# A change to a kernel

A Trainium2 kernel in Tile. Each change is traced through the code before it is run; then its result is given, and at the end why.

## The inputs

From the reference program:

~~~python
D_MODEL = 1024
BATCH = 1
SEQ = 128
DEPTH = 1
DEC_BATCH = 1
DEC_SEQ = 1024
PAST_LEN = 128
GRID_W = 64
GLA_HEADS = 4
GLA_DK = D_MODEL // 16
GLA_DV = D_MODEL // 8
GLA_LOWRANK = 16
GLA_GATE_NORM = 16.0
HGRN_HEADS = 4
HGRN_EXPAND = D_MODEL // 8
HGRN_DV = D_MODEL // 8
GLA_KW = GLA_HEADS * GLA_DK
GLA_VW = GLA_HEADS * GLA_DV
HGRN_KW = HGRN_HEADS * HGRN_EXPAND
HGRN_VW = HGRN_HEADS * HGRN_DV
IN_SIZES = (GLA_KW, GLA_KW, GLA_VW, GLA_VW, 2 * GLA_LOWRANK, HGRN_KW, 2 * HGRN_KW, HGRN_VW, HGRN_VW)
IN_WIDTH = GLA_KW * 2 + GLA_VW * 2 + 2 * GLA_LOWRANK + HGRN_KW * 3 + HGRN_VW * 2
FFN_HIDDEN = ((8 * D_MODEL // 3 + 127) // 128) * 128
CONV_W = 3
CHUNK = 16
EPS = 1e-6
kernel_name = 'hybrid_gla_hgrn2_diffusion_step'
_drawn_inputs = setup_inputs
def setup_inputs(seed: int = 0) -> dict:
    key = jax.random.key(seed)
    ks = jax.random.split(key, 24)
    n = lambda i, shape: jax.random.normal(ks[i], shape, jnp.float32)
    return {
        'x_prompt': n(0, (BATCH, SEQ, D_MODEL)),
        'x_sample': n(1, (DEC_BATCH, DEC_SEQ, D_MODEL)),
        'state_gla': 0.5 * n(2, (DEC_BATCH, DEPTH, 2, GLA_HEADS, GLA_DK, GLA_DV)),
        'state_hgrn': 0.5 * n(3, (DEC_BATCH, DEPTH, 2, HGRN_HEADS, HGRN_EXPAND, HGRN_DV)),
        'c': n(4, (DEC_BATCH, D_MODEL)),
        'c_ctx': n(5, (D_MODEL,)),
        'w_ada': 0.5 * D_MODEL ** -0.5 * n(6, (DEPTH, D_MODEL, 6 * D_MODEL)),
        'b_ada': 0.02 * n(7, (DEPTH, 6 * D_MODEL)),
        'norm1': 1.0 + 0.02 * n(8, (DEPTH, D_MODEL)),
        'norm2': 1.0 + 0.02 * n(9, (DEPTH, D_MODEL)),
        'w_in': D_MODEL ** -0.5 * n(10, (DEPTH, D_MODEL, IN_WIDTH)),
        'w_gla_up': GLA_LOWRANK ** -0.5 * n(11, (DEPTH, 2, GLA_LOWRANK, GLA_KW)),
        'b_gla': 0.1 * n(12, (DEPTH, 2, GLA_KW)),
        'hgrn_lb': 0.5 * n(13, (DEPTH + 1, 2, HGRN_KW)),
        'gla_norm': 1.0 + 0.02 * n(14, (DEPTH, GLA_DV)),
        'hgrn_norm': 1.0 + 0.02 * n(15, (DEPTH, HGRN_DV)),
        'w_out': D_MODEL ** -0.5 * n(16, (DEPTH, D_MODEL, D_MODEL)),
        'w_ffn_up': D_MODEL ** -0.5 * n(17, (DEPTH, D_MODEL, 2 * FFN_HIDDEN)),
        'ffn_conv': (CONV_W * CONV_W) ** -0.5 * n(18, (DEPTH, CONV_W, CONV_W, 2 * FFN_HIDDEN)),
        'b_ffn_conv': 0.02 * n(19, (DEPTH, 2 * FFN_HIDDEN)),
        'w_ffn_down': FFN_HIDDEN ** -0.5 * n(20, (DEPTH, FFN_HIDDEN, D_MODEL)),
        'final_norm': 1.0 + 0.02 * n(21, (D_MODEL,)),
    }
def setup_inputs(seed=0):
    import zlib
    import numpy as np
    out = dict(_drawn_inputs(seed))
    spreads = {}
    factors = {'state_gla': 8.0,
     'state_hgrn': 7.513,
     'norm2': 8.0,
     'gla_norm': 8.0,
     'hgrn_norm': 8.0,
     'b_ffn_conv': 8.0,
     'final_norm': 2.749}
    for name, (base, spread) in spreads.items():
        noise = np.random.default_rng([zlib.crc32(name.encode()), seed]).standard_normal(out[name].shape)
        drawn = base * np.exp(spread * noise) if base else spread * noise
        out[name] = __import__('jax').numpy.asarray(drawn.astype(out[name].dtype))
    for name, factor in factors.items():
        out[name] = (out[name] * factor).astype(out[name].dtype)
    return out
~~~

## The kernel

This version passes the check below. Parts that the changes do not touch are left out, as marked.

~~~python
from contextlib import ExitStack, nullcontext
from itertools import chain
import concourse.bass as bass
import concourse.tile as tile
from concourse import mybir
from concourse._compat import with_exitstack
F32 = mybir.dt.float32
F32R = mybir.dt.float32r
BF16 = mybir.dt.bfloat16
U8 = mybir.dt.uint8
AF = mybir.ActivationFunctionType
ALU = mybir.AluOpType
PSUM = bass.MemoryType.PSUM
DRAM = bass.MemoryType.DRAM
P = 128
D = 1024
NS = 1024
NT = 1152
NTILE = 9
KT = 8
BL = 384
NHID = 22
NPAIR = 11
# ... lines 24 to 29 stand in the diff
EPS = 1e-6
def aps(t, off, dims, p0=0, p1=P):
    b = t[p0:p1, off : off + 1]
    return bass.AP(b.tensor, b.offset, [list(b.ap[0])] + [list(d) for d in dims])
def flat(t):
    n = len(t.shape)
    if n == 2:
        return t
    names = " ".join("abcdef"[: n - 1])
    return t.rearrange(f"p {names} -> p ({names})")
@with_exitstack
def kernel_body(ctx: ExitStack, tc: tile.TileContext, ins, outs, stop=None):
    nc = tc.nc
    y_prompt, y_sample, new_gla, new_hgrn = outs
    def pool(stack, name, bufs, space=None, side=None):
        kw = {} if space is None else {"space": space}
        if side is not None:
            kw["side"] = side
        return stack.enter_context(tc.tile_pool(name=name, bufs=bufs, reuse_waits="tile", **kw))
    mm = nc.tensor.matmul
    anchor = {}
    def after(key):
        return tc.issue_after(anchor[key].ins) if key in anchor else nullcontext()
# ... lines 53 to 61 left out
    low_masks = mixc.tile([P, NLOW, LB], U8, name="low_masks")
# ... lines 63 to 67 left out
    scr_merged = [[dram.tile([P, 2, 2, BL], F32, name=f"scr_m{p}_{b}") for b in range(3)] for p in range(4)]
# ... lines 69 to 79 left out
    slots = {"w": [wpa], "raw": [rawp], "n": 0, "fixed": None, "raws": [], "hold": False, "held": []}
# ... lines 81 to 83 left out
    def next_raw():
        slots["raws"].append(slots["raws"].pop(0))
        return slots["raws"][-1]
    def load_w(srcs, shape, eng):
        if slots["fixed"]:
            raw = next_raw()
            hi, lo = slots["fixed"].pop(0)
            slots["fixed"].append((hi, lo))
        else:
            wp = turn("w")
            raw = turn("raw").tile([P] + shape, F32, name="raw", tag="raw")
            hi = wp["h"].tile([P] + shape, F32R, name="wh", tag="wh")
            lo = wp["l"].tile([P] + shape, F32R, name="wl", tag="wl")
        if isinstance(srcs, (list, tuple)):
            n = shape[-1] // len(srcs)
            for i, src in enumerate(srcs):
                anchor["load"] = nc.sync.dma_start(raw[..., i * n : (i + 1) * n], src)
        else:
            anchor["load"] = nc.sync.dma_start(raw, srcs)
        def split():
            nc.scalar.activation(hi, raw, AF.Copy)
            split_lo(eng, lo, raw, hi)
        if slots["hold"]:
            slots["held"].append(split)
# ... lines 108 to 141 left out
    def seq_cols(c):
        seq.append((1, lambda: w_cols(w_in, c, nc.gpsimd)))
    def seq_wide(c):
        seq.append((2, lambda: w_wide(w_in, [c], nc.gpsimd)))
    stored = set()
    def seq_w_out(*fs):
        for f in fs:
            stored.add(len(seq))
            seq.append((1, lambda f=f: split_w_out(f)))
# ... lines 151 to 177 left out
    seq.append((1, held_cols))
    n_in = len(seq)
    for f in (0, 1, 2, 7):
        seq.append((1, lambda f=f: reload_w_out(f)))
    seq.append((1, lambda: reload_w_out(0)))
# ... lines 183 to 198 left out
    def seq_product(p):
        for j in range(NPAIR):
            seq.append((1, lambda j=j: load_pair(p, j)))
    for p in (1, 2, 6):
        seq_product(p)
    seq.append((0, lambda: split_prompt()))
    for f in range(NHID):
        seq.append((1, lambda f=f: w_rows(w_down, f, nc.vector)))
# ... lines 207 to 209 left out
    def prefetch_w(limit=99):
        slots = 0
        k = pos["used"]
        while k < pos["end"] and slots + seq[k][0] <= min(limit, pos["slots"]):
            slots += seq[k][0]
            if k >= pos["issued"]:
                pos["got"].append(seq[k][1]())
# ... lines 217 to 222 left out
            prefetch_w()
        pos["used"] += 1
        return pos["got"][pos["used"] - 1]
    def next_ws(n):
        prefetch_w()
        pos["used"] += n
        return pos["got"][pos["used"] - n : pos["used"]]
    es_ps1 = ExitStack()
    ps_mm = pool(es_ps1, "ps_mm", 2, PSUM)
    ps_lv = pool(es_ps1, "ps_lv", 2, PSUM)
    ps_x = pool(es_ps1, "ps_x", 1, PSUM)
    ps_o = pool(es_ps1, "ps_o", 2, PSUM)
    ps_a = pool(es_ps1, "ps_a", 1, PSUM)
    es_h = ExitStack()
    hp = pool(es_h, "h1", 48, side="right")
    es1 = ExitStack()
    pjp = pool(es1, "pj", 13)
    es0 = ExitStack()
    rowp = pool(es0, "rows", 1)
    wap_ = pool(es0, "wa", 12)
    xp = pool(es0, "x", 3)
    tp = pool(es0, "t", 7)
    crow = rowp.tile([16, P], F32, name="crow")
    nc.sync.dma_start(crow[0:8, :], ins["c_ctx"].rearrange("(k p) -> k p", p=P))
    nc.sync.dma_start(crow[8:16, :], ins["c"].rearrange("o (k p) -> (o k) p", p=P))
    nc.sync.dma_start(ident, ins["ident"])
    modr = {}
    def load_bias(gi, g):
        nc.vector.memset(modr[g], 0.0)
        t = modr[g][:, :]
        pitch = list(t.ap[0])[0]
        for v in range(2):
            dst = bass.AP(t.tensor, t.offset + v * pitch, [[32 * pitch, 4], [1, 512]])
# ... lines 256 to 264 left out
    def ada_mm(ps, piece, kt, js):
        for i, j in enumerate(js):
            mm(
                ps[32 * j : 32 * j + 32, :],
# ... lines 269 to 275 left out
    def ada_finish(g, ps):
        nc.vector.tensor_tensor(modr[g], ps, modr[g], op=ALU.add)
# ... lines 278 to 304 left out
    def rstd_of(sq_pool, x, tag, junk=None):
        if junk is None:
# ... lines 307 to 310 left out
        anchor["pow"] = nc.gpsimd.tensor_tensor(st[:, 1:2], st[:, 0:1], mhalf[:, 0:1], op=ALU.pow)
# ... lines 312 to 326 left out
    for i in range(2):
        ps = (ps_a, ps_mm)[i].tile([2 * 32, 512], F32, name="ada", tag=("ada", "mm")[i])
        psA.append(ps)
        for kt in range(KT):
# ... lines 331 to 334 left out
            for j in range(2):
                mm(
                    ps[32 * j : 32 * j + 32, :],
# ... lines 338 to 390 left out
    def modulate(g, xns, s, b, hi, lo, psum, tpool, lo_eng, each=None, t_act=(), kts=range(KT)):
        for kt in kts:
# ... lines 393 to 397 left out
            parts = [(0, BL, 1)] if g < 2 else [(0, 2 * P, 1), (2 * P, BL, 0)]
            for c0, c1, v in parts:
                if kt in t_act:
                    nc.scalar.activation(
                        t[:, c0:c1], pt[:, c0:c1], AF.Identity, scale=s(kt, v), bias=b(kt, v)
                    )
                    continue
# ... lines 405 to 408 left out
            for (c0, c1, hp_), (_, _, lp_) in zip(h_, l_):
                nc.scalar.activation(hp_, t[:, c0:c1], AF.Copy)
                split_lo(lo_eng[kt % len(lo_eng)], lp_, t[:, c0:c1], hp_)
            if each is not None:
                each(kt, t)
    h1h = [[hp.tile([P, BL], F32R, name=f"h1h{k}", tag="h") for _ in range(3)] for k in range(KT)]
    h1l = [[hp.tile([P, BL], F32R, name=f"h1l{k}", tag="h") for _ in range(3)] for k in range(KT)]
    def proj_d(w, b):
        hi, lo = w
        ps = ps_mm.tile([P, BL], F32, name="mm", tag="mm")
        n = 0
        for kt in range(KT):
            for a, h in ((hi, h1h), (hi, h1l), (lo, h1h)):
                mm(ps, a[:, kt, :], h[kt][b], start=(n == 0), stop=(n == 23))
                n += 1
        return ps
    def new_pj(nm):
        return pjp.tile([P, BL], F32, name=nm, tag="pj")
    def evac(ps, nm, scale=1.0):
        t = new_pj(nm)
        nc.scalar.activation(t, ps, AF.Copy, scale=scale)
        return t
    first_q, first_k = {}, {}
    for g in (2, 1, 0):
# ... lines 433 to 436 left out
        plr = ps_mm.tile([P, BL], F32, name="mm", tag="mm")
        parts_lr = []
        def lr_part(kt, t):
            parts_lr.append((kt, t))
# ... lines 441 to 443 left out
            while parts_lr:
                kt, t = parts_lr.pop()
                j = kt % 4
                with tc.issue_after(last.ins) if last is not None else nullcontext():
                    last = mm(
# ... lines 449 to 455 left out
        for i in range(2):
            if g == 2 and i == 1:
                ada_first(1)
            modulate(
# ... lines 460 to 465 left out
                ((ps_o, "o"), (ps_lv, "lv")),
# ... lines 467 to 473 left out
        nc.scalar.activation(lrs, plr, AF.Copy)
# ... lines 475 to 483 left out
            first_k[1] = evac(proj_d(wk, 1), "kj")
            first_q[0] = evac(proj_d(wq, 0), "qj", 0.125)
            first_k[0] = evac(proj_d(wk, 0), "kj")
    mraw = wap_.tile([P, 7, P], F32, name="mraw", tag="wa")
    nc.sync.dma_start(mraw, ins["masks"])
    nc.vector.tensor_copy(masks, mraw)
    for j in range(0, P, LB):
        nc.vector.tensor_copy(low_masks[j : j + LB], mraw[j : j + LB, 0:NLOW, j : j + LB])
    es0.close()
    s2 = const.tile([P, KT, 2], F32, name="s2")
    b2 = const.tile([P, KT, 2], F32, name="b2")
    gate1, conv_c, last_head, w_late, again = {}, [], [], {}, {}
    vp = pool(es1, "v", 4)
# ... lines 497 to 506 stand in the diff
    ORDER = (2, 1, 0)
    T_ORDER = (6, 7, 8, 3, 4, 5, 0, 1, 2)
    def proj_d_steps(w, b, done):
        hi, lo = w
        ps = ps_mm.tile([P, BL], F32, name="mm", tag="mm")
        n = 0
        for kt in range(KT):
            for a, h in ((hi, h1h), (hi, h1l), (lo, h1h)):
                anchor["fill"] = mm(ps, a[:, kt, :], h[kt][b], start=(n == 0), stop=(n == 23))
                n += 1
            if kt == KT - 1:
                done(ps)
            yield 3 * BL
    def proj_t_steps(w, t, done):
        ps = ps_mm.tile([P, 2 * P], F32, name="mm", tag="mm")
        ts_ = slice(t % 3 * P, (t % 3 + 1) * P)
        n = 0
        for kt in range(KT):
            hi, lo = w[kt // 4]
            for h, a in ((h1h, hi), (h1h, lo), (h1l, hi)):
                anchor["fill"] = mm(
                    ps, h[kt][t // 3][:, ts_], a[:, kt % 4, :], start=(n == 0), stop=(n == 23)
                )
                n += 1
            if kt == KT - 1:
                done(ps)
            yield 3 * 2 * P
    def cols_steps(into, nm, scale=1.0):
        w = next_w()
        for b in ORDER:
            def done(ps, b=b):
                into[b] = evac(ps, nm, scale)
            yield from proj_d_steps(w, b, done)
    def v_steps(into):
        w = next_w()
        vs = [vp.tile([P, NTILE, P], F32, name="v", tag="v") for _ in range(2)]
        into.extend(vs)
        for t in T_ORDER:
            def done(ps, t=t):
                for i in range(2):
                    nc.scalar.activation(vs[i][:, t, :], ps[:, i * P : (i + 1) * P], AF.Copy)
            yield from proj_t_steps(w, t, done)
    def g_steps(into, norm_col):
        w = next_w()
        for b in range(3):
            def done(ps, b=b):
                g = new_pj("g")
                with after("exp"):
                    anchor["sigmoid"] = nc.scalar.activation(g, ps, AF.Sigmoid)
                nc.vector.scalar_tensor_tensor(
                    g, ps, vcol[:, norm_col : norm_col + 1], g, op0=ALU.mult, op1=ALU.mult
                )
                into[b] = g
            yield from proj_d_steps(w, b, done)
    D_COLS, V_COLS = 9 * KT * BL, 3 * NTILE * KT * 2 * P
# ... lines 562 to 564 left out
    for n in range(6):
        u = Group()
        u.gla = n < 2
        u.hd = n - 2
        u.tau = n
        u.heads = [(0, 64), (64, P)] if u.gla else [(0, P)]
        u.q, u.k, u.f, u.bb = {}, {}, {}, {}
        u.v, u.g = [], [{} for _ in u.heads]
        u.tot, u.res, u.stf, u.stb = {}, {}, {}, {}
        groups.append(u)
# ... lines 575 to 578 left out
    def fill_steps():
        early = []
        for f in range(2):
            early.append(qp.tile([P, 2, BL], F32R, name="me", tag="Q"))
# ... lines 583 to 586 left out
        conv_c.append(late.tile([P, 396], F32, name="convc"))
# ... lines 588 to 613 left out
        with tc.issue_after(held.ins):
            ws[2] = next_w()
        nc.sync.dma_start(wos[4].bitcast(F32), scr_wo[4])
        ms.append(load_merged(0, 3))
        ws.update({f: (t[:, 0, :], t[:, 1, :]) for f, t in wos.items()})
# ... lines 619 to 628 left out
        for b in range(2):
            if b == 1:
                ms = [load_merged(b, p) for p in range(4)]
            for i in range(3):
                t = 3 * b + i
                xs = flat(vp.tile([P, NTILE, P], F32, name="v", tag="v"))
# ... lines 635 to 637 left out
                for half, f in FIRST if t == 0 else [(half, f) for half in range(2) for f in range(7)]:
                    cs = slice(half * 512, (half + 1) * 512)
                    if f == 0:
                        pss[half] = ps_mm.tile([P, 512], F32, name="mm", tag="mm")
                    ps = pss[half]
                    for n, (a, wi) in enumerate(((0, 0), (0, 1), (1, 0))):
                        lhs = early[f][:, a, ts_] if b == 0 and f < 2 else ms[f // 2][:, f % 2, a, ts_]
                        anchor["fill"] = mm(ps, lhs, ws[f][wi][:, cs], start=(f + n == 0), stop=(f == 6 and n == 2))
                    if f == 6:
                        e = evp.tile([P, 512], F32, name="ev", tag="ev")
                        nc.vector.tensor_tensor(e, ps, gate[:, cs], op=ALU.mult)
                        nc.vector.tensor_tensor(e, e, xs[:, cs], op=ALU.add)
                        nc.gpsimd.dma_start(scr_pre[t][:, cs], e)
                    yield 3 * 512
                if t == 0:
                    cv = ins["ffn_conv"].rearrange("o a b (k p) -> (o a b k) p", p=P)
                    cr = flat(vp.tile([P, NTILE, P], F32, name="v", tag="v"))
# ... lines 655 to 662 left out
                if t == 4:
                    pos["end"] = n_in + 4
                    w_late.update({f: ws[f] for f in range(1, 7)})
# ... lines 666 to 668 left out
    parts = [(v_steps, (groups[0].v,), V_COLS)]
    pairs = {}
    def part_cols(into, nm, scale=1.0):
        parts.append((cols_steps, (into, nm, scale), D_COLS))
    def part_v(into):
        parts.append((v_steps, (into,), V_COLS))
    def part_g(n):
        u = groups[n]
        for i in range(len(u.heads)):
            parts.append((g_steps, (u.g[i], col["gla_norm" if u.gla else "hgrn_norm"]), D_COLS))
# ... lines 679 to 691 left out
    parts.append((fill_steps, (), FILL_COLS))
    def all_steps():
        for fn, args, _ in parts:
            yield from fn(*args)
    GOALS = [0] + [c * D_COLS for c in (5.5, 11.5, 18.1, 23.7, 28.6)] + [30 * D_COLS + FILL_COLS - REST_COLS]
    wupp = pool(es1, "wup", 1)
    def start_group(u):
        if u.gla:
# ... lines 700 to 708 left out
        for d, st, c in ((0, u.stf, 0), (1, u.stb, 7)):
            st[c] = stp.tile([P, P], F32, name="st", tag="st")
            nc.sync.dma_start(st[c], src[d])
    def gates(u, b):
        fb = fbp.tile([P, 2, BL], F32, name="fb", tag="fb")
        k = kp.tile([P, 2, BL], F32, name="k", tag="k")
        if u.gla:
# ... lines 716 to 718 left out
            for d in range(2):
                ps = ps_o.tile([P, BL], F32, name="o", tag="o")
                mm(ps, u.wup[:, d, :], lrs, start=True, stop=True)
                bc = vcol[:, col["b_gla"] + 2 * d + u.tau : col["b_gla"] + 2 * d + u.tau + 1]
                first = nc.scalar.activation(k[:, d, :], ps, AF.Abs, bias=bc)
                pss.append(ps)
                bcs.append(bc)
            with tc.issue_after(first.ins), after("sigmoid"):
                ld = nc.scalar.preload_act_table_set("natural_log_exp_and_others")
            with tc.issue_after(ld.ins):
                for d in range(2):
                    a = k[:, d, :]
                    f = fb[:, 1 - d, :]
                    nc.scalar.activation(a, a, AF.Exp, scale=-1.0)
# ... lines 733 to 735 left out
                    anchor["exp"] = nc.scalar.activation(f, f, AF.Exp, scale=1.0 / 16.0)
            nc.scalar.activation(k[:, 0, :], u.k[b], AF.Copy)
            nc.vector.tensor_copy(k[:, 1, :], u.k[b])
            return fb, k, u.k[b]
        for i, src in ((1, u.f[b]), (0, u.bb[b])):
# ... lines 741 to 743 left out
            with after("exp"):
                nc.scalar.activation(fb[:, i, :], src, AF.Sigmoid)
                nc.scalar.activation(k[:, dd, :], src, AF.Sigmoid, scale=-1.0)
            nc.vector.tensor_scalar(fb[:, i, :], fb[:, i, :], oc, lc, op0=ALU.mult, op1=ALU.add)
            nc.vector.tensor_scalar(k[:, dd, :], k[:, dd, :], oc, None, op0=ALU.mult)
        k0 = flat(sp.tile([P, 3, P], F32, name="k0", tag="S"))
        nc.gpsimd.tensor_tensor(k0, k[:, 0, :], k[:, 1, :], op=ALU.add)
        return fb, k, k0
    def levels(u, b, fb, k, k0):
        q = u.q[b]
        Q = qp.tile([P, 2, BL], F32, name="Q", tag="Q")
        Qf_, kf_, ff_ = flat(Q), flat(k), flat(fb)
        nc.vector.tensor_tensor(Q, fb, q.unsqueeze(1).to_broadcast([P, 2, BL]), op=ALU.mult)
        S = [sp.tile([P, 3, P], F32, name="S", tag="S") for _ in u.heads]
        SL = [S_[:, :, 0:LB] for S_ in S]
        u.res[b] = (S, Q)
        def halves(lev):
# ... lines 761 to 767 stand in the diff
            return t
        def update(lev):
            h, NB = halves(lev)
            mix = [[BL + h, 2], [2 * h, NB], [1, h]]
            qm = aps(Qf_, 0, mix)
            nc.vector.tensor_tensor(qm, qm, aps(ff_, 2 * h - 1, [[BL - h, 2], [2 * h, NB], [0, h]]), op=ALU.mult)
            km = aps(kf_, 0, mix)
            nc.vector.tensor_tensor(
                km, km, aps(ff_, BL + 2 * h - 1, [[-(BL + h), 2], [2 * h, NB], [0, h]]), op=ALU.mult
            )
            t2 = aps(ff_, 2 * h - 1, [[BL, 2], [2 * h, NB]])
            nc.vector.tensor_tensor(t2, t2, aps(ff_, h - 1, [[BL, 2], [2 * h, NB]]), op=ALU.mult)
        def queries(lev, src, i, j, r0, r1):
            c = i * P + j * LB
            if lev < NLOW:
                h = 1 << max(lev, 0)
                if src is not Q:
                    return src[r0:r1, c : c + LB]
                return aps(Qf_, c, [[2 * h, LB // (2 * h)], [BL + h, 2], [1, h]], r0, r1)
            w = LB << (lev - NLOW)
            o = 1 - j * LB // w % 2
            c = i * P + j * LB // (2 * w) * 2 * w + o * w
            return (src[r0:r1, o] if src is Q else src[r0:r1])[:, c : c + w]
        def burst(*parts):
            widths = [LB << max(lev - NLOW, 0) for lev, _, _ in parts]
            pss = [ps_lv.tile([P, 3 * sum(widths)], F32, name="lv", tag="lv") for _ in u.heads]
            strips, at = [], 0
            for w in widths:
                strips.append([ps[:, at : at + 3 * w].rearrange("p (i n) -> p i n", i=3) for ps in pss])
                at += 3 * w
            last = anchor.get("paced")
            with tc.high_priority(offset=BURST_AHEAD):
                for (lev, keys, src), got in zip(parts[::-1], strips[::-1]):
                    for i in range(3):
                        for j in range(P // LB):
                            js = slice(j * LB, (j + 1) * LB)
                            for ps, (r0, r1) in zip(got, u.heads):
                                with tc.issue_after(last.ins) if last is not None else nullcontext():
                                    last = mm(
                                        ps[js, i, :],
                                        keys[r0:r1, i * P + j * LB : i * P + (j + 1) * LB],
                                        queries(lev, src, i, j, r0, r1),
                                        start=True,
                                        stop=True,
                                        skip_group_check=True,
                                    )
            return strips, last
        def keep(lev, strip):
            for S_, SL_, ps in zip(S, SL, strip):
                if lev < NLOW:
                    nc.vector.copy_predicated(SL_, low_masks[:, lev : lev + 1, :].to_broadcast([P, 3, LB]), ps)
                    continue
                w = LB << (lev - NLOW)
                n = P // w
                nc.vector.copy_predicated(
                    S_.rearrange("p i (j n) -> p i j n", j=n),
# ... lines 824 to 854 stand in the diff
        for i in (2, 1, 0):
            c = 3 * b + i
            need = [d for d in range(2) if not (d == 0 and c == 7) and not (d == 1 and c == 0)]
            yield "keys", 0
            pku = ps_x.tile([P, 4, P], F32, name="x", tag="x")
            pk, pu = pku[:, 0:2, :], pku[:, 2:4, :]
            for d in need:
                nc.tensor.transpose(pk[:, d, :], k[:, d, i * P : (i + 1) * P], ident)
            kts = ktp.tile([P, 2, P], F32, name="kt", tag="kt")
            d0, d1 = need[0], need[-1] + 1
            nc.scalar.activation(kts[:, d0:d1, :], pk[:, d0:d1, :], AF.Copy)
            yield "product", 0
            for d in need:
                for v, (r0, r1) in zip(u.v, u.heads):
                    anchor["mm"] = mm(pu[r0:r1, d, :], kts[:, d, r0:r1], v[:, c, :], start=True, stop=True, skip_group_check=True)
            if c == 8:
                for d in range(2):
                    o = stp.tile([P, P], F32, name="st", tag="st")
                    nc.scalar.activation(o, pu[:, d, :], AF.Copy)
                    nc.gpsimd.dma_start(u.new(d), o)
            else:
                if 0 in need:
                    u.stf[c + 1] = stp.tile([P, P], F32, name="st", tag="st")
                    nc.scalar.activation(u.stf[c + 1], pu[:, 0, :], AF.Copy)
                if 1 in need:
                    u.stb[c - 1] = stp.tile([P, P], F32, name="st", tag="st")
# ... lines 881 to 893 left out
    def out_first(u, i, b):
        r0, r1 = u.heads[i]
        S, Q = u.res[b][0][i], u.res[b][1]
        po = ps_o.tile([P, 3, P], F32, name="o", tag="o")
        for j in range(3):
# ... lines 899 to 901 left out
            anchor["mm"] = mm(o, S[:, j, :], u.v[i][:, c, :], start=True, stop=(c == 8))
            if c < 8:
                mm(o, Q[r0:r1, 1, cs], u.stf[c][r0:r1, :], start=False, stop=False)
                anchor["mm"] = mm(o, Q[r0:r1, 0, cs], u.stb[c][r0:r1, :], start=False, stop=True)
        return out_norm(u, po)
    def out_norm(u, po):
        on = (pjp if u is groups[5] else op_).tile([P, 3, P], F32, name="on", tag="pj" if u is groups[5] else "on")
# ... lines 909 to 913 left out
        for j in range(3):
            nc.scalar.activation(on[:, j, :], po[:, j, :], AF.Copy, scale=ss[:, 1, j : j + 1])
        return on
    def out_inter(u, b):
        Q = u.res[b][1]
        pos_ = [ps_o.tile([P, 3, P], F32, name="o", tag="o") for _ in u.heads]
        for j in range(2 if b == 2 else 3):
            c = 3 * b + j
            for d, st in ((1, u.stf[c]), (0, u.stb[c])):
                for po, (r0, r1) in zip(pos_, u.heads):
                    anchor["mm"] = mm(
                        po[:, j, :],
                        Q[r0:r1, d, j * P : (j + 1) * P],
# ... lines 927 to 932 left out
    def out_scores(u, b, pos_):
        for S_, v, po in zip(u.res[b][0], u.v, pos_):
            for j in range(3):
                anchor["mm"] = mm(
                    po[:, j, :], S_[:, j, :], v[:, 3 * b + j, :], start=False, stop=(j == 2), skip_group_check=True
# ... lines 938 to 940 left out
    def out_second(u, i, b, on):
# ... lines 942 to 944 left out
        rs = flat(on)
        nc.vector.tensor_tensor(rs, pt, u.g[i][b], op=ALU.mult)
        if u is groups[5]:
            nc.scalar.activation(last_head[b][:, 0, :], rs, AF.Copy)
            split_lo(nc.vector, last_head[b][:, 1, :], rs, last_head[b][:, 0, :])
            return
        if u is groups[2] or u is groups[4]:
            hi = flat(vp.tile([P, NTILE, P], F32R, name="hi", tag="v"))[:, 0:BL]
# ... lines 953 to 955 left out
        nc.scalar.activation(hi, rs, AF.Copy)
        split_lo(nc.vector, lo, rs, hi)
        f = 2 * u.tau + i if u.gla else 4 + u.hd
        for j, part in enumerate((hi, lo)):
            nc.gpsimd.dma_start(scr_merged[f // 2][b][:, f % 2, j, :], part.bitcast(F32))
        merged_done.add((f, b))
    def out_steps(u):
        if u.gla:
            for b, (first, second) in enumerate(((7, 9), (10, 12), (15, 17)) if u.tau == 0 else ((9, 11), (12, 14), (15, 17))):
                yield "half", first
                pos_ = out_inter(u, b)
                yield "full", first
                ons = out_scores(u, b, pos_)
                for i, on in enumerate(ons):
                    yield "full", second
                    out_second(u, i, b, on)
            return
        before = None
        for b in range(3):
            yield "full", 3 + b
            on = out_first(u, 0, b)
            if before is not None:
                yield "full", 4 + b
                out_second(*before)
            before = (u, 0, b, on)
        yield "full", 7
        out_second(*before)
    class Steps:
        def __init__(self, it):
            self.it = it
            self.next = next(it, None)
        def step(self, kind, slot=99):
            if self.next is None or self.next[0] != kind or self.next[1] > slot:
                return False
            self.next = next(self.it, None)
            return True
        def drain(self):
            while self.next is not None:
                self.step(self.next[0])
# ... lines 995 to 997 left out
    def ada_load(spare=False):
        if ada_todo:
            g, kt, half = ada_todo.pop(0)
            if spare:
                piece = flat(vp.tile([P, NTILE, P], F32, name="v", tag="v"))[:, 0:1024]
                piece = piece.rearrange("p (j n) -> p j n", j=4)
            else:
                piece = rawp.tile([P, 4, 256], F32, name="raw", tag="raw")
# ... lines 1006 to 1008 left out
            ada_open.append((g, kt, half, piece))
    def ada_product():
# ... lines 1011 to 1015 left out
        for j in range(4):
            mm(
# ... lines 1018 to 1024 left out
        if kt == KT - 1 and half == 1:
            modr[g] = rawp.tile([P, 512], F32, name="modr", tag="raw")
            load_bias("ABC".index(g), g)
            nc.vector.tensor_tensor(modr[g], ada_ps[g], modr[g], op=ALU.add)
            nc.gpsimd.dma_start(scr_mod[g], modr[g])
    def drain(it):
        for _ in it:
            pass
    steps, streamed = all_steps(), 0
    def stream(goal, after):
        nonlocal streamed
        while streamed < goal:
            with tc.issue_after(after.ins) if after is not None else nullcontext():
                got = next(steps, None)
# ... lines 1039 to 1046 stand in the diff
        if n == 0:
            start_group(u)
            ready = gates(u, 2)
        if n == 5:
            anchor.pop("paced")
        for bi, b in enumerate(ORDER):
            fb, k, k0 = ready
# ... lines 1054 to 1066 stand in the diff
                    if b > 0:
                        ready = gates(u, b - 1)
                    else:
# ... lines 1070 to 1076 stand in the diff
                                while slots["held"]:
                                    slots["held"].pop(0)()
                        outs_.step("full", at)
                        if part == 1:
# ... lines 1081 to 1087 stand in the diff
            states = Steps(state_steps(u, b, k))
        outs_.drain()
        outs_ = Steps(out_steps(u))
    tail = 0
    for it in (states, outs_):
        while it.next is not None:
            it.step(it.next[0])
            tail += 1
            stream(GOALS[6] + REST_COLS * tail / 13, anchor["mm"])
    drain(steps)
    while ada_todo or ada_open:
        ada_load()
        ada_product()
    ran = {}
    def run(eng, fn):
        if ran.get("free"):
            return fn()
        with tc.issue_after(ran[eng].ins) if eng in ran else nullcontext():
            ran[eng] = fn()
    UP0 = ("11", "12", "21", "22", "s1", "s2", "s4", "s3")
    def prepare_up():
# ... lines 1109 to 1119 left out
        def split(nm, place, keep):
            hi = fbp.tile([P, 512], F32R, name="up_hi", tag="fb")
            lo = fbp.tile([P, 512], F32R, name="up_lo", tag="fb") if keep else r[place].bitcast(F32R)
            run("act", lambda: nc.scalar.activation(hi, r[place], AF.Copy))
            run("dve", lambda: split_lo(nc.vector, lo, r[place], hi))
# ... lines 1125 to 1141 left out
    es1.close()
# ... lines 1143 to 1147 left out
    pos.update(end=n_out, slots=2)
# ... lines 1149 to 1175 left out
    def gate_bc(t, js, v):
        for half, j in enumerate(js):
            pt = ps_p.tile([P, 512], F32, name="x", tag="x")
            rr = 32 * j + v
            run("pe", lambda: mm(pt, ident[:, rr : rr + 1].to_broadcast([P, P]), modr["B"], start=True, stop=True))
            run("act", lambda: nc.scalar.activation(t[:, half * 512 : (half + 1) * 512], pt, AF.Copy))
    def scaled(kt, v, dst, src):
        if kt % 2:
            run("act", lambda: nc.scalar.activation(
                dst, src, AF.Identity, scale=s2[:, kt, v : v + 1], bias=b2[:, kt, v : v + 1]
# ... lines 1186 to 1197 left out
    def half_hi(nm, n, raw):
        run("act", lambda: nc.scalar.activation(HB["h"][nm][:, :, pieces[n]], raw, AF.Copy))
# ... lines 1200 to 1235 left out
    def norm(t):
        if t > 4:
            new_xn(t)
        run("act", lambda: nc.scalar.activation(xns[t], xts[t], AF.Copy, scale=sts[t][:, 1:2]))
# ... lines 1240 to 1273 left out
    def modulate_prompt(kt):
        run("act", lambda: nc.scalar.activation(
            again["p"][:, kt, :], turned["p", kt // 4][:, kt % 4, :], AF.Identity, scale=s2[:, kt, 0:1], bias=b2[:, kt, 0:1]
        ))
    def head7(t):
        us[t] = ps_u.tile([P, D], F32, name="u", tag="u")
        ts_ = slice(t % 3 * P, (t % 3 + 1) * P)
        def fn():
            for n, (a, wi) in enumerate(((0, 0), (0, 1), (1, 0))):
                for cs in (slice(0, 512), slice(512, D)):
                    last = mm(
# ... lines 1285 to 1289 left out
    def heads(t, n0, n1):
        if n0 == 0:
            us[t] = ps_u.tile([P, D], F32, name="u", tag="u")
        def product(at):
            f = HEADS[t][at]
            for n, (a, wi) in enumerate(((0, 0), (0, 1), (1, 0))):
                lhs = last_head[2][:, a, (t - 6) * P : (t - 5) * P] if f == 7 else mhs_[t][:, f, a, :]
                for cs in (slice(0, 512), slice(512, D)):
                    last = mm(
                        us[t][:, cs], lhs, w_late[f][wi][:, cs], start=(at + n == 0), stop=(at == 7 and n == 2)
                    )
            return last
        for at in range(n0, n1):
            run("pe", lambda: product(at))
# ... lines 1304 to 1390 left out
    for nm, fs in (("b22", (3, 4)), ("t2", (5, 6))):
        for x, f in zip("hl", fs):
# ... lines 1393 to 1442 left out
    accs.update({i: accp.tile([P, NT], F32, name=f"acc{i}") for i in (1, 3)})
    tmp.update({i: accs[i][:, 0:1024].rearrange("p (k n) -> p k n", k=4) for i in (1, 3)})
# ... lines 1445 to 1448 left out
    def next_slots(now, before22):
        for x in range(4):
            r2, r1 = [now["s1"], before22], [now["s4"], now["21"]]
            new = dict(zip(("21", "22"), r2 if x % 2 == 0 else r2[::-1]))
            new.update(zip(("11", "12"), r1 if x < 2 else r1[::-1]))
            if (new["21"] < new["11"]) == (new["22"] < new["12"]):
                new.update(s1=now["11"], s4=now["s2"], s2=now["12"], s3=now["s3"])
                yield new
# ... lines 1457 to 1469 left out
    SLOT = plan_slots([dict(zip(("21", "22", "11", "12", "s1", "s4", "s2", "s3"), (6, 7, 4, 0, 3, 8, 2, 5)))])
    def sorted_by_slot(c, names):
        return sorted(names, key=lambda nm: SLOT[c][nm])
    def at(c, nm):
# ... lines 1474 to 1477 left out
    def load_row(c, row):
        for half in range(2):
            c0 = c * P if row == 1 else HID + c * P
            nc.sync.dma_start(
                at(c, f"{row}{half + 1}"),
                w_up[half * 512 : (half + 1) * 512, c0 : c0 + P].rearrange("(k p) c -> p k c", p=P),
            )
    def split_parts(c, names):
# ... lines 1486 to 1489 left out
        raw = flat(t[:, first : first + len(ss)])
        dims = [[1, 512]] if len(ss) == 1 else [[(ss[1] - ss[0]) * 512, 2], [1, 512]]
        hi, lo = (aps(flat(W[k]), ss[0] * 512, dims) for k in "hl")
        if len(ss) == 2:
            raw = raw.rearrange("p (s n) -> p s n", s=2)
        return lambda: nc.scalar.activation(hi, raw, AF.Copy), lambda eng: split_lo(eng, lo, raw, hi)
# ... lines 1496 to 1499 left out
    def weight_sums(c, eng):
        r = {nm: at(c, nm) for nm in SLOT[c]}
# ... lines 1502 to 1505 left out
    def up_product(dst, c, a, b, start, stop, kts=range(4)):
        n = 3 * kts[0]
        for kt in kts:
            for x, y in (("h", "h"), ("h", "l"), ("l", "h")):
                last = mm(
# ... lines 1511 to 1525 left out
    def load_first(nm, dst=None):
        for i, x in enumerate("hl"):
            to = dst[x] if dst else W[x][:, SLOT[0][nm]]
            nc.sync.dma_start(flat(to).bitcast(F32), scr_up[i][:, UP0.index(nm)])
# ... lines 1530 to 1547 left out
    def prompt_work():
# ... lines 1549 to 1551 left out
        run("act", lambda: nc.scalar.activation(HB["h"]["p"], again["p"], AF.Copy))
# ... lines 1553 to 1559 left out
    def second_sum(to, a, b, op, eng):
        return eng.tensor_tensor(at(1, to), at(1, a), at(1, b), op=op)
# ... lines 1562 to 1573 left out
    def first_sums():
        F, S = u[0]
# ... lines 1576 to 1578 left out
        run("dve", lambda: tt(S[:, 512:NS], S[:, 0:512], copies["p5"], op=ALU.add))
# ... lines 1580 to 1589 left out
    def conv_tiles(c):
# ... lines 1591 to 1596 left out
        used.append(ab)
# ... lines 1598 to 1612 left out
    def sum_copy(i, src):
        sums_todo.append(lambda: nc.gpsimd.dma_start(sums[i], src))
    def sum_add(i, src):
        for q in range(0, P, 32):
            qs = slice(q, q + 32)
            sums_todo.append(lambda qs=qs: nc.gpsimd.dma_start(sums[i][qs], src[qs], accum_op=ALU.add))
# ... lines 1619 to 1626 left out
    def conv_rows(u, ch, acc, ra=0, rb=NROW):
        wc = lambda t: convc[:, t * 44 + ch : t * 44 + ch + 1]
        bc = vcol[:, col["conv_b"] + ch : col["conv_b"] + ch + 1]
        anchor["rows"] = nc.scalar.activation(
            acc[:, ra * GRID : rb * GRID], u[:, ra * GRID : rb * GRID], AF.Identity, bias=bc, scale=wc(4)
# ... lines 1632 to 1634 left out
        for dy in (-1, 0, 1):
            for dx in (-1, 0, 1):
                if dy == 0 and dx == 0:
                    continue
# ... lines 1639 to 1650 left out
    def conv_prompt(pp, ch, acc):
        wc = lambda t: convc[:, t * 44 + ch : t * 44 + ch + 1]
        bc = vcol[:, col["conv_b"] + ch : col["conv_b"] + ch + 1]
        nc.scalar.activation(acc[:, NS:NT], pp, AF.Identity, bias=bc, scale=wc(4))
# ... lines 1655 to 1663 left out
    def copy(c, nm, src):
        fn = lambda: nc.scalar.activation(copies[nm], src, AF.Copy)
        if c == 0:
            return run("act", fn)
        anchor["copy"] = fn()
# ... lines 1669 to 1690 left out
    def up_prompt(c, half):
        pk = pks[c]
        a, b = sorted(SLOT[c][f"{row}{half + 1}"] for row in (1, 2))
        def products():
            for kt in range(4):
                for n, (h, x) in enumerate((("h", "h"), ("h", "l"), ("l", "h"))):
                    last = mm(
                        pk,
                        HB[h]["p"][:, 4 * half + kt, :],
                        aps(flat(W[x]), a * 512 + kt * P, [[(b - a) * 512, 2], [1, P]]),
# ... lines 1701 to 1706 left out
    def prompt_columns(c):
# ... lines 1708 to 1714 left out
        with after("conv") if c < 2 else nullcontext():
            conv_prompt(pp[:, 1 if up_first else 0, :], c, acc[c][0])
            conv_prompt(pp[:, 0 if up_first else 1, :], 22 + c, acc[c][1])
    def second_conv(c):
        with tc.issue_after(anchor["conv"].ins):
            conv_rows(u[c][1], 22 + c, acc[c][1])
    def second_gate(c):
        accg, accu = acc[c]
        with after("p1") if c == 0 else nullcontext():
            nc.scalar.activation(accg, accg, AF.Silu)
        gs[c] = accg
        last = nc.gpsimd.tensor_tensor(accg, accg, accu, op=ALU.mult)
        nc.gpsimd.dma_start(scr_g[c], accg)
        if sums_todo and c > 0:
            with tc.issue_after(last.ins):
# ... lines 1730 to 1737 left out
    for c in range(NHID + 1):
# ... lines 1739 to 1742 left out
        if c == 0:
            u[0].append(ps_u.tile([P, NS], F32, name="u", tag="u"))
# ... lines 1745 to 1778 left out
        if c > 0:
            if last_c:
                up(c, 3, range(2))
            u[c].append(ps_u.tile([P, NS], F32, name="u", tag="u"))
            up(c, 1)
            if c == 1:
                anchor["p1"] = anchor["copy"]
# ... lines 1786 to 1800 left out
        if c and n:
            with tc.issue_after(anchor["p1"].ins) if c == 1 else nullcontext():
# ... lines 1803 to 1806 left out
        F, S = u[c]
# ... lines 1808 to 1819 left out
        copy_pt = lambda: nc.scalar.activation(pt_t, pks[c], AF.Copy)
        if c == 0:
            run("act", copy_pt)
            with tc.issue_after(ran["act"].ins), tc.issue_after(ran["dve"].ins):
                anchor["conv"] = conv_rows(F, c, acc[c][0])
            ran["act"] = anchor["rows"]
        else:
            copy_pt()
        if c > 0 and n:
            with tc.issue_after(anchor["copy"].ins) if c == 1 else nullcontext():
                split_slots(n, ("s2", "s4"), nc.gpsimd)
        if c == 1:
            with tc.issue_after(anchor["copy"].ins):
                split_slots(n, ("21", "22"), nc.gpsimd)
            load_row(n + 1, 2)
        if c > 0:
            if not last_c:
                up(c, 7)
            nc.vector.tensor_tensor(S[:, 512:NS], S[:, 0:512], copies["p5"], op=ALU.add)
        if c > 0:
            anchor["conv"] = conv_rows(F, c, acc[c][0])
# ... lines 1841 to 1853 left out
    slots["fixed"] = [tuple(flat(W[k][:, a : a + 2]) for k in "hl") for a, _ in last_pairs(SLOT)]
    slots["fixed"] += [tuple(wpc.tile([P, D], F32R, name=f"w{k}{i}") for k in "hl") for i in range(3)]
    slots["raws"] = [flat(t[:, 2 * i : 2 * i + 2]) for t in (ra, sr) for i in range(2)]
    slots["raws"] += [wpc.tile([P, D], F32, name=f"raw{i}") for i in range(2)]
    pos.update(end=len(seq), slots=6)
# ... lines 1859 to 1866 left out
    def load_gates():
        for v in (1, 0):
            gate2[v] = gpp.tile([P, D], F32, name=f"gate2_{v}")
            for half in range(2):
                rr = 32 * (2 + half) + v
                with tc.issue_after(anchor["load"].ins):
# ... lines 1873 to 1876 left out
    def split_prompt():
        for c0 in range(0, NHID, 8):
# ... lines 1879 to 1883 left out
            nc.scalar.activation(g_ph[:, cs], raw, AF.Copy)
            split_lo(nc.vector, g_pl[:, cs], raw, g_ph[:, cs])
    def load_y(t):
        ys[t] = yp.tile([P, D], F32, name=f"y{t}", tag=f"y{4 if t == 8 else t}")
        with tc.issue_after(anchor["load"].ins):
# ... lines 1889 to 1897 left out
    def square(t, half, cs=None, to=None):
        fs = cs or HF[half]
        to = half if to is None else to
        junk = ep.tile([P, 512], BF16, name="junk2", tag="junk2")[:, 0 : fs.stop - fs.start]
        nc.scalar.activation(junk, ys[t][:, fs], AF.Square, accum_out=sq[t][:, to : to + 1])
    def finish_root(t, first, parts=None):
        q = sq[t]
        nc.vector.tensor_scalar(q[:, 2:3], q[:, first : first + 1], 1.0 / D, EPS, op0=ALU.mult, op1=ALU.add)
        for i in parts or (1 - first,):
            nc.vector.scalar_tensor_tensor(q[:, 2:3], q[:, i : i + 1], 1.0 / D, q[:, 2:3], op0=ALU.mult, op1=ALU.add)
        nc.gpsimd.tensor_tensor(q[:, 3:4], q[:, 2:3], mhalf[:, 0:1], op=ALU.pow)
        nc.scalar.activation(ys[t][:, HF[first]], ys[t][:, HF[first]], AF.Copy, scale=q[:, 3:4])
    def finish_rest(t, first):
        y, q, last = ys[t], sq[t], 1 - first
# ... lines 1912 to 1920 left out
    def load_norm():
        with tc.issue_after(anchor["load"].ins):
            nc.sync.dma_start(fn, ins["final_norm"].rearrange("(o d) -> o d", o=1).to_broadcast([P, D]))
    def product(banks, start, stop, done, tail=0, head=0, beside={}, last=None):
        for js in ([tuple(range(head))] if head else []) + [(j,) for j in range(head, NPAIR - tail)] + ([tuple(range(NPAIR - tail, NPAIR))] if tail else []):
            ws = [next_w() for _ in js] if len(js) == 1 else next_ws(len(js))
            if js[0] in beside:
                beside[js[0]]()
            for i in range(4):
                ts_ = slice(i * P, (i + 1) * P)
                cols = pieces if last and i == 3 and js[-1] == NPAIR - 1 else (slice(0, 512),)
                for cs in cols:
                    for j, w in zip(js, ws):
                        for n, (a, b) in enumerate(((0, 0), (0, 1), (1, 0))):
                            with tc.issue_after(anchor["down"].ins) if j < head else nullcontext():
                                anchor["down"] = mm(
# ... lines 1937 to 1947 left out
    def copy_bank(into, nm):
        def done(i):
            into[i] = cp.tile([P, 512], F32, name=nm, tag=nm)
            nc.scalar.activation(into[i], xb[i], AF.Copy)
        return done
    def bank(pool_, nm):
        return [p.tile([P, 512], F32, name=nm, tag=nm) for p in pool_ for _ in range(2)]
    xb = bank(ps_b, "xb")
    anchor["down"] = ran["pe"]
# ... lines 1957 to 1973 left out
    for c in range(NHID):
# ... lines 1975 to 1977 left out
        for n, (a, w) in enumerate(((g_ph, hi), (g_ph, lo), (g_pl, hi))):
            for half in range(2):
                mm(yb[half], a[:, c, :], w[:, HF[half]], start=(c == 0 and n == 0), stop=(c == NHID - 1 and n == 2))
# ... lines 1981 to 2001 left out
    def last_piece(i, cs):
# ... lines 2003 to 2005 left out
        if cs.start:
            with tc.issue_after(added.ins):
                finish_rest(i - 1, 0)
            finish_root(i, 0, parts=(1, 4))
# ... lines 2010 to 2022 left out
def _constants():
# ... lines 2024 to 2027 left out
    for lev in range(7):
        m[:, lev, :] = (x >> lev) == 1
# ... lines 2030 to 2036 left out
def build(nc, shapes, outs_kind="ExternalOutput", stop=None):
    ins = {
        n: nc.dram_tensor(f"in_{n}_dram", s, dt, kind="ExternalInput").ap() for n, (s, dt) in shapes.items()
    }
    outs = [
        nc.dram_tensor(f"out_{i}_dram", s, F32, kind="ExternalOutput").ap() for i, (s, _) in enumerate(_OUTS)
# ... lines 2043 to 2045 left out
def kernel(**inputs):
# ... lines 2047 to 2051 left out
    arrays.update(_constants())
# ... lines 2053 to 2056 left out
~~~

## The check

Each version is built for the chip and then run in the instruction-level simulator with its race detector on. The run must end, and the outputs must be finite and agree with the reference within bounds. A version can fail by a data race, a semaphore race, a deadlock, NaN or inf, wrong values, a read of memory that it has not written, or a refusal by the build. The simulator fills memory that was never written with NaN and refuses most reads of bytes that still belong to an earlier tile. Tile gives a tile its slot at its first write; tiles of one tag take their slots in the order in which the code first writes them, while other ready work may be reordered; a deadlock over slots is found when the kernel is built. The race detector takes semaphore waits and drains, with what follows from them, as order. Queue order serves between TensorE's matmuls and transposes, except in the row-tile case below; on another engine it does not order a compute instruction's write after an earlier compute instruction's read, whatever the distance. It also counts as data races, when nothing orders them, two engines on one PSUM bank and 32-partition quadrant, reads included; two matmuls from different row tiles of one tiling mode into one bank and quadrant; and two Pool instructions in which different Q7 cores both read or both write the same 16 partitions, the cores being counted from each operand's start partition. A wait on an engine's compute instruction covers its earlier compute instructions. Most reads of SBUF or PSUM bytes last written under another tensor's name are refused, padding included.

## Change 1, to the kernel above

~~~diff
--- before.py
+++ after.py
@@ -24,6 +24,7 @@
 HID = 2816
 GRID = 64
 BURST_AHEAD = 1000
+BURSTS = {True: (2, 4, 6), False: (2, 6)}
 NLOW = 5
 LB = 32
 NROW = 16
@@ -497,10 +498,9 @@
     fbp = pool(es1, "fb", 2)
     kp = pool(es1, "k", 2)
     ktp = pool(es1, "kt", 2)
-    mp = pool(es1, "m15", 3)
     stp = pool(es1, "stt", 23)
     qp = pool(es1, "q", 5)
-    sp = pool(es1, "s", 8)
+    sp = pool(es1, "s", 11)
     op_ = pool(es1, "on", 3)
     sm = pool(es1, "small", 4)
     BN = [slice(b * BL, (b + 1) * BL) for b in range(3)]
@@ -761,7 +761,7 @@
             return 1 << lev, BL >> (lev + 1)
         def mixed(src, lev):
             h, NB = halves(lev)
-            t = mp.tile([P, BL], F32, name="m15", tag="m15")
+            t = flat(sp.tile([P, 3, P], F32, name="m15", tag="S"))
             nc.scalar.activation(
                 aps(t, 0, [[2 * h, NB], [h, 2], [1, h]]), aps(src, 0, [[2 * h, NB], [BL + h, 2], [1, h]]), AF.Copy
             )
@@ -824,31 +824,35 @@
                     masks[:, lev : lev + 1, :].rearrange("p o (j n) -> p o j n", j=n).to_broadcast([P, 3, n, w]),
                     ps.unsqueeze(2).to_broadcast([P, 3, n, w]),
                 )
-        k_0 = mixed(kf_, 0)
-        (diag, s0), last = burst((-1, k0, q), (0, k_0, Q))
-        for SL_, ps in zip(SL, diag):
-            nc.scalar.activation(SL_, ps, AF.Copy, scale=2.0 if u.gla else 1.0)
-        keep(0, s0)
-        update(0)
-        yield last
-        for lev in (1, 3, 5):
-            ka, qa = mixed(kf_, lev), mixed(Qf_, lev)
-            update(lev)
-            kb = mixed(kf_, lev + 1)
-            yield last
-            strips, last = burst((lev, ka, qa), (lev + 1, kb, Q))
-            for n in range(2):
-                keep(lev + n, strips[n])
-            update(lev + 1)
-            if lev == 3:
-                for S_, SL_ in zip(S, SL):
-                    for j in range(LB, P, LB):
-                        nc.scalar.activation(S_[j : j + LB, :, j : j + LB], SL_[j : j + LB], AF.Copy)
-            if lev == 5:
+        def place():
+            for S_, SL_ in zip(S, SL):
+                for j in range(LB, P, LB):
+                    nc.scalar.activation(S_[j : j + LB, :, j : j + LB], SL_[j : j + LB], AF.Copy)
+        last = None
+        parts = [(-1, k0, q)]
+        for lev in range(7):
+            if lev in BURSTS[u.gla]:
+                parts.append((lev, mixed(kf_, lev), Q))
+                strips, last = burst(*parts)
+                for (at, _, _), strip in zip(parts, strips):
+                    if at < 0:
+                        for SL_, ps in zip(SL, strip):
+                            nc.scalar.activation(SL_, ps, AF.Copy, scale=2.0 if u.gla else 1.0)
+                        continue
+                    if at == NLOW:
+                        place()
+                    keep(at, strip)
+                parts = []
+                update(lev)
+            else:
+                parts.append((lev, mixed(kf_, lev), mixed(Qf_, lev)))
+                update(lev)
+            if lev == 6:
                 tl = sm.tile([P, 2, 3], F32, name="tl", tag="tl")
                 nc.vector.tensor_copy(tl, aps(ff_, P - 1, [[BL, 2], [P, 3]]))
                 u.tot[b] = tl
             yield last
+            last = None
         yield last
     def state_steps(u, b, k):
         tl = u.tot[b]
@@ -1039,8 +1043,10 @@
             if got is None:
                 return
             streamed += got
+    def behind(last):
+        return tc.issue_after(last.ins) if last is not None else nullcontext()
     none = Steps(iter(()))
-    states, outs_, ready = none, none, None
+    states, outs_, ready, last = none, none, None, None
     for n, u in enumerate(groups):
         if not u.gla:
             u.v = [u.vpair[u.hd % 2]]
@@ -1054,13 +1060,13 @@
             lv = levels(u, b, fb, k, k0)
             for slot in range(8):
                 at = 8 * bi + slot
-                last = anchor["mm"] = next(lv)
+                last = anchor["mm"] = next(lv) or last
                 if (2, 0, 6) <= (n, bi, slot) < (5, 0, 0) and slot % 2 == 0:
-                    with tc.issue_after(last.ins):
+                    with behind(last):
                         with tc.high_priority(offset=BURST_AHEAD):
                             ada_product()
                         ada_load(spare=(n, bi) >= (2, 2))
-                with tc.issue_after(last.ins):
+                with behind(last):
                     outs_.step("half", at)
                     states.step("product")
                 if slot == 5 and (b > 0 or n < 5):
@@ -1070,7 +1076,7 @@
                         start_group(groups[n + 1])
                         ready = gates(groups[n + 1], 2)
                 for part in range(2):
-                    with tc.issue_after(last.ins):
+                    with behind(last):
                         if part == 0:
                             states.step("keys")
                             if n == 5:
@@ -1081,7 +1087,7 @@
                             outs_.step("full", at)
                     goal = GOALS[n] + (GOALS[n + 1] - GOALS[n]) * (16 * bi + 2 * slot + part + 1) / 48
                     stream(goal, None if n == bi == 0 else anchor["mm"] if n == 5 else last)
-                    if n < 5 and slot % 2 == 0 and part == 1:
+                    if n < 5 and slot + 2 in BURSTS[u.gla] and part == 1:
                         anchor["paced"] = anchor["fill"]
             drain(lv)
             states.drain()
~~~

### Trace

1. The hunks, in order.
   - A constant `BURSTS = {True: (2, 4, 6), False: (2, 6)}` appears.
   - Pool `m15` (3 slots) goes and `sp` grows from 8 to 11.
   - `mixed` takes its tile from `sp`, tag "S", shape [128, 3, 128] flattened to [128, 384].
   - The body of `levels` is rewritten. Parts are gathered over several levels and issued in one burst, into `ps_lv` tiles of tag "lv". `place()` replaces the `lev == 3` copies.
   - The generator now yields None on slots without a burst.
   - The main loop gains `behind(last)`, keeps the old `last` through `next(lv) or last`, and sets `anchor["paced"]` when `slot + 2 in BURSTS[u.gla]`.

2. SBUF space. An "S" tile is 3·128·4 = 1536 B, and an m15 tile was 384·4 = 1536 B. 8 + 3 slots become 11 slots, so the total is unchanged.

3. PSUM width of a burst. `widths` is 32 for levels up to 5 and 64 for level 6.
   - First burst, parts −1, 0, 1, 2: 3·128 = 384 fp32, 1536 B.
   - GLA second, levels 3 and 4: 192 fp32. GLA third, levels 5 and 6: 288.
   - HGRN second, levels 3 to 6: 3·(32+32+32+64) = 480 fp32, 1920 B.

   The Trainium skill gives a bank as 2 KiB, 512 fp32, so every burst fits one bank.

4. Does gathering levels change the values? `mixed(kf_, lev)` and `mixed(Qf_, lev)` copy before `update(lev)` changes k, Q and f, so the snapshots hold the state of their level. The closing level of a burst passes `Q` itself, and `update(lev)` follows the burst in the code, so Tile orders it as a write after a read. `keep` then runs in rising level order. `place()` runs at level 5, after levels 0 to 4 are merged in the narrow strip and before the wide writes. The values look sound.

5. Is `last` ever used before it is set? At n = 0, slots 0 and 1 yield None with outer `last` None, so `behind` gives `nullcontext()`. `anchor["mm"]` becomes None there. `stream(goal, None if n == bi == 0 ...)` passes None. The `.ins` use on `anchor["paced"]` comes only through `burst`, which takes a missing value. The printed lines close this one.

6. The slots of tag "S" now hold three kinds of tile: the score tiles S, HGRN's `k0`, and every mixed copy. A tile occupies its slot from first write to last access, which for these tiles is a read. S is first written by the copy after the first burst (`nc.scalar.activation(SL_, ps, ...)`), so it holds nothing during slots 0 to 1 or before the burst of slot 2. A mixed copy is held until its burst's matmuls have read it.

7. Mixed copies per burst. Up to slot 2: level 0 k and Q, level 1 k and Q, level 2 k, which is 5. GLA later bursts: 3 each. HGRN second burst: levels 3, 4, 5 with two each and level 6 with one, which is 7. The old code never needed more than 3, in their own pool.

8. Group 0 (GLA, two heads, k0 is `u.k[b]`, not in this tag). bi = 0: 5 mixed, then 2 S + 3. bi = 1: 2 + 5 = 7, then 4 + 3. bi = 2: 4 + 5 = 9, then 6 + 3 = 9. All within 11. Six S tiles remain for group 0's outputs.

9. Group 1 (GLA). Group 0's outputs run here; with tau 0 their marks are 7, 10 and 15. bi = 0, slots 0 to 2: 6 + 5 = 11, exactly full. After the burst the five are released and 2 S follow: 8, then 8 + 3 = 11 at slot 4 and again at slot 6. Mark 7 frees 2, leaving 6. bi = 1: 6 + 5 = 11, then 8 + at most 3. Marks 10 and 15 free the rest of group 0. bi = 2: 4 + 5 = 9, then 6 + 3 = 9, with one more for `k0` of group 2, taken by `gates(groups[n + 1], 2)` at slot 5. Group 1 just fits.

10. Group 2 (HGRN), bi = 0. Group 1's outputs start only now, through `outs_ = Steps(out_steps(u))`. Group 1 has tau 1, so its marks are (9, 11), (12, 14), (15, 17). Its S tiles are read in `out_scores`, first at mark 9, which is bi = 1, slot 1. So all six are held through bi = 0. `k0` for b = 2 is held as well, since the first burst's part `(-1, k0, q)` reads it. The mixed copies are five. That gives 6 + 1 + 5 = 12 against 11 slots.

11. Can any of the twelve be released earlier? `k0` and the four earlier mixed copies are read by the burst at level 2, which needs the twelfth tile, `mixed(kf_, 2)`, as its keys. They cannot go first. That leaves the S tiles of group 1.

12. Could `out_scores` of group 1 be reordered ahead of that burst? At mark 9 the call `outs_.step("half", at)` runs under `behind(last)`. In group 2's bi = 1, slots 0 and 1 yield None, so `last` is the last burst matmul of bi = 0, from slot 6. `out_inter`'s matmuls are therefore placed after that burst on TensorE, and so is `out_scores`, called under `behind(last)` too. That burst chains through updates of k and Q and through code order of the tag to the burst of slot 2. The cycle is closed: the slot for `mixed(kf_, 2)` waits for a read of S, which waits for the later burst, which waits for `mixed(kf_, 2)`.

13. Does the rest of the group offer a way round? If slots 0 to 2 fitted, slots 3 to 6 would ask for 6 old S, 1 new S and 7 mixed copies, plus the next `k0` from `gates(u, b - 1)` at slot 5: 15 at slot 6, again before mark 9. This exceeds 11 by itself. The former 8 slots did cover their need: 6 S + one new S + the next `k0` is 8.

14. Remaining places, briefly. Left-out lines could only add tiles to this tag, not release the six S earlier, since `out_scores` at its printed mark reads them. The paced test fires at slot 0, 2 or 4 and reads `anchor["fill"]`; nothing there alters the count.

15. Weighing. Values, PSUM widths and SBUF bytes hold. Tag "S" is over-committed in group 2, on every schedule, because tiles of a tag are first written in code order and the releasing reads are pinned behind the blocked burst. The forecast is a slot deadlock reported while the kernel is built.

Verdict before the run: it deadlocks (chance of passing: 4 in 100).

### Result

The version deadlocked.

~~~text
DeadlockException: Deadlock detected!
Tile k_4563 (needed by I-4565, InstActivation from kernel.py::746) is waiting for a slot of tag 'k' (without tag= or offset=, a tile's tag is its name) of pool 'k' (bufs=2); all of that tag's slots are held by k_3523, k_4088.
Tile m15_4358 (needed by I-4359, InstActivation from kernel.py::765) is waiting for a slot of tag 'S' of pool 's' (bufs=11); all of that tag's slots are held by S_2518, S_2519, S_3096, S_3097, S_3710, S_3711, k0_4097, m15_4260, m15_4262, m15_4305, m15_4307.
Tile fb_5112 (needed by I-5114, InstActivation from kernel.py::745) is waiting for a slot of tag 'fb' (without tag= or offset=, a tile's tag is its name) of pool 'fb' (bufs=2); all of that tag's slots are held by fb_4087, fb_4562.
Tile v_5329 (needed by I-5330, InstDMACopy from kernel.py::1012) is waiting for a slot of tag 'v' (without tag= or offset=, a tile's tag is its name) of pool 'v' (bufs=4); all of that tag's slots are held by v_2032, v_2033, v_4194, v_4195.
Tile wh_4603 (needed by I-4606, InstActivation from kernel.py::105) is waiting for a slot of tag 'wh' (without tag= or offset=, a tile's tag is its name) of pool 'wh' (bufs=3); all of that tag's slots are held by wh_3930, wh_3936, wh_4597.
Tile raw_4690 (needed by I-4691, InstDMACopy from kernel.py::1012) is waiting for a slot of tag 'raw' (without tag= or offset=, a tile's tag is its name) of pool 'raw' (bufs=2); all of that tag's slots are held by raw_4602, raw_4608.
If the tiles on a line above must be live at the same time, raise bufs= for their tag or give some of them another tag.
  line 2060, in kernel: build(nc, {n: (a.shape, mybir.dt.from_np(a.dtype)) for n, a in arrays.items()})
  line 2050, in build: with tile.TileContext(nc, schedule_with_timeline_sim=True) as tc:
~~~

## Why change 1 failed

Another version passed the same check. Against the failing version:

~~~diff
--- before.py
+++ after.py
@@ -237,7 +237,7 @@
     es_h = ExitStack()
     hp = pool(es_h, "h1", 48, side="right")
     es1 = ExitStack()
-    pjp = pool(es1, "pj", 13)
+    pjp = pool(es1, "pj", 10)
     es0 = ExitStack()
     rowp = pool(es0, "rows", 1)
     wap_ = pool(es0, "wa", 12)
@@ -498,9 +498,10 @@
     fbp = pool(es1, "fb", 2)
     kp = pool(es1, "k", 2)
     ktp = pool(es1, "kt", 2)
-    stp = pool(es1, "stt", 23)
+    mp = pool(es1, "m15", 7)
+    stp = pool(es1, "stt", 20)
     qp = pool(es1, "q", 5)
-    sp = pool(es1, "s", 11)
+    sp = pool(es1, "s", 8)
     op_ = pool(es1, "on", 3)
     sm = pool(es1, "small", 4)
     BN = [slice(b * BL, (b + 1) * BL) for b in range(3)]
@@ -761,7 +762,7 @@
             return 1 << lev, BL >> (lev + 1)
         def mixed(src, lev):
             h, NB = halves(lev)
-            t = flat(sp.tile([P, 3, P], F32, name="m15", tag="S"))
+            t = mp.tile([P, BL], F32, name="m15", tag="m15")
             nc.scalar.activation(
                 aps(t, 0, [[2 * h, NB], [h, 2], [1, h]]), aps(src, 0, [[2 * h, NB], [BL + h, 2], [1, h]]), AF.Copy
             )
~~~

By the check's own statement, tiles of one tag are first written in code order. A slot is released only after every access to its holder, its last read included.

The change moved every mixed copy into the score tiles' tag: `t = flat(sp.tile([P, 3, P], F32, name="m15", tag="S"))`. It also held copies over several levels, because `burst(*parts)` runs only when `lev in BURSTS[u.gla]`. At the first HGRN group the first burst needs five copies. `k0` is still to be read by its part `(-1, k0, q)`. Six score tiles of the preceding GLA group are still waiting for `out_scores`. That is 6 + 1 + 5 = 12 tiles for 11 slots.

The message prints this state: six `S_` tiles, `k0_4097` and four `m15_` tiles hold the slots, and `m15_4358` waits. The reads that would free the score tiles are issued behind a later burst through `behind(last)`, so the wait closes on itself. The lines for `k`, `fb`, `v`, `wh` and `raw` are likely followers.

The repair gives the copies a pool of their own, `mp = pool(es1, "m15", 7)`. Seven is the largest need, levels 3 to 6 of HGRN. It returns `sp` to 8. Space comes from `pjp`, `stp` and the three slots taken back from `sp`: 3·1536 + 3·512 + 3·1536 = 10752 B = 7·1536 B. This cures the cycle. In the kernel before the change, a separate `m15` pool of 3 protected it.

On a chip. The build stops while the instructions are being ordered, so no program exists and nothing reaches a chip.

The trace in hindsight. The forecast was right. Step 10 decided it: twelve tiles at the first burst of the first HGRN group, with `mixed(kf_, 2)` the one left out. The message confirms the count holder by holder. Step 12 supplied the closing edge: slots 0 and 1 yield None, so `outs_.step("half", at)` sits behind the burst of slot 6.

Recounted: 5, 3 and 7 copies per burst; 11 slots exactly full in the second GLA group; 15 tiles at slot 6; strips of 384, 192, 288 and 480 fp32. 

The result settles that the left-out lines release none of the six early. That the six belong to the preceding group is read from the code; the ids only agree with it. Step 13's later shortage was not run, since the build stopped first. No second fault was named.

To carry over. When a change moves temporaries into another tag's pool and also holds them longer, count that tag's live tiles at each first write, including tiles of the preceding group whose last reads are issued behind later work.
